# A change to a kernel

A Trainium2 kernel in raw Bass. Each change is traced through the code before it is run; then its result is given, and at the end why.

## The inputs

From the reference program:

~~~python
D_MODEL = 1024
BATCH = 1
SEQ = 256
DEPTH = 1
MEM_LEN = 256
DA_HEADS = 8
DA_HEAD_DIM = 64
DA_QK = DA_HEADS * 2 * DA_HEAD_DIM
DA_V = DA_HEADS * 2 * DA_HEAD_DIM
Q_BLOCK = 128
SSD_EXPAND = 2
SSD_INNER = SSD_EXPAND * D_MODEL
SSD_HEAD_DIM = 64
SSD_HEADS = SSD_INNER // SSD_HEAD_DIM
SSD_GROUPS = 4
SSD_HEADS_PER_GROUP = SSD_HEADS // SSD_GROUPS
SSD_STATE = 128
SSD_CONV = 4
SSD_CHUNK = 128
SSD_CONV_DIM = SSD_INNER + 2 * SSD_GROUPS * SSD_STATE
XA_HEADS = 4
XA_HEAD_DIM = D_MODEL // XA_HEADS
D_FF = 2816
N_BRANCH = 2
IN_SIZES = (DA_QK, DA_QK, DA_V, SSD_INNER, SSD_CONV_DIM, SSD_HEADS, N_BRANCH * D_MODEL)
IN_WIDTH = DA_QK + DA_QK + DA_V + SSD_INNER + SSD_CONV_DIM + SSD_HEADS + N_BRANCH * D_MODEL
NORM_EPS = 1e-6
SUBLN_EPS = 1e-5
HY_WIDTH = 512
HY_ORDER = 2
SHORT_CONV = 3
FILTER_EMB = 33
FILTER_HIDDEN = 64
DECAY_TARGET = 1e-2
FAST_DECAY = 0.3
SLOW_DECAY = 1.5
MIN_DECAY = math.log(DECAY_TARGET) / SLOW_DECAY
MLA_HEADS = 8
QK_NOPE = 64
V_DIM = 64
def setup_inputs(seed=0):
    out = dict(first_inputs(seed))
    for name, value in second_inputs(seed + 1).items():
        if name != "x":
            out[name + "_2"] = value
    return out
def setup_inputs(seed=0):
    import zlib
    import numpy as np
    out = dict(_drawn_inputs(seed))
    spreads = {}
    factors = {'ffn1_pre_g': 3.074,
     'ffn1_post_g': 4.753,
     'mix_post_g': 4.131,
     'b_gate': 8.0,
     'da_lambda_q1': 8.0,
     'da_subln_g': 6.563,
     'ssd_conv_b': 4.035,
     'ssd_norm_g': 5.479,
     'xa_pre_g': 4.973,
     'xa_post_g': 4.904,
     'mem_norm_g': 3.29,
     'ffn2_pre_g': 7.162,
     'ffn2_post_g': 8.0,
     'g_norm_2': 8.0,
     'b_gate_2': 21.402,
     'b_short_2': 8.0,
     'b_f1_2': 8.0,
     'freq_1_2': 8.0,
     'b_f2_2': 8.0,
     'freq_2_2': 8.0,
     'hy_bias_2': 5.097,
     'g_cq_2': 64.0,
     'w_uq_2': 3.772,
     'g_ckv_2': 64.0,
     'g_qn_2': 64.0,
     'g_kn_2': 64.0}
    for name, (base, spread) in spreads.items():
        noise = np.random.default_rng([zlib.crc32(name.encode()), seed]).standard_normal(out[name].shape)
        drawn = base * np.exp(spread * noise) if base else spread * noise
        out[name] = __import__('jax').numpy.asarray(drawn.astype(out[name].dtype))
    for name, factor in factors.items():
        out[name] = (out[name] * factor).astype(out[name].dtype)
    return out
~~~

## The kernel

This version passes the check below. Parts that the changes do not touch are left out, as marked.

~~~python
import math
from contextlib import ExitStack
import numpy as np
import concourse.bass as bass
from concourse import mybir
F32 = mybir.dt.float32
F32R = mybir.dt.float32r
I32 = mybir.dt.int32
ALU = mybir.AluOpType
ACT = mybir.ActivationFunctionType
AX = mybir.AxisListType
P = 128
SEQ = 256
TOK = SEQ // P
D = 1024
KD = D // P
D_FF = 2816
FF_TILES = D_FF // P
# ... lines 19 to 21 left out
DA_DIM = 64
# ... lines 23 to 25 left out
SSD_CONV = 4
XBC = 3072
XA_HEADS = 4
XA_DIM = 256
LAM_INIT = 0.8 - 0.6 * math.exp(-0.3 * 0)
HY = 512
HY_TILES = HY // P
# ... lines 33 to 36 left out
QK_DIM = QK_NOPE + QK_ROPE
Q_LORA, KV_LORA = 384, 256
# ... lines 39 to 43 left out
BLOCK = 2048
RING = 3
STAGES = 3
TURN = 3
assert RING == STAGES == TURN
PAIRS = FF_TILES // 2
PAIR_TURNS = PAIRS - 2
# ... lines 51 to 54 left out
    def add(stage, w, cols, kt=KD, row=0):
# ... lines 56 to 62 left out
    def plain(stage, w, at, n, width=256, kt=KD):
# ... lines 64 to 92 left out
def up_at(n, j):
    return FIRST[f"ffn{n}"] + (j if j < 2 else 2 + 3 * (j // 2 - 1) + 2 * (j % 2))
def down_at(n, c):
    return FIRST[f"ffn{n}"] + (3 * c + 3 if c < PAIRS - 1 else 3 * PAIRS - 1)
BLOCKS = weight_blocks()
NBLOCK = len(BLOCKS)
assert NBLOCK % RING == 0
FIRST = {}
# ... lines 101 to 145 left out
def program(nc, a, out):
    with ExitStack() as ctx:
        def sb(name, shape, dt=F32, scope=ctx):
            return scope.enter_context(nc.sbuf_tensor("sb_" + name, shape, dt))
        sems = {}
        def S(name):
            if name not in sems:
                sems[name] = ctx.enter_context(nc.semaphore("s_" + name))
            return sems[name]
        w_raw = [sb(f"w_raw{i}", [P, BLOCK]) for i in range(RING)]
        w_hi = [sb(f"w_hi{i}", [P, BLOCK], F32R) for i in range(STAGES)]
        w_lo = [sb(f"w_lo{i}", [P, BLOCK], F32R) for i in range(STAGES)]
# ... lines 158 to 175 left out
        def col(name, i=0, n=1):
            at = COLS[name][0] + i
            return cols[:, at:at + n]
# ... lines 179 to 217 left out
        ssd_conv = place(60, "ssd_conv", [P, 2, 2, SEQ])
# ... lines 219 to 253 left out
        xa_q = place(16, "xa_q", [P, KD, SEQ])
# ... lines 255 to 272 left out
        gate2 = place(0, "gate2", [P, 16, SEQ])
        z_hy = place(16, "z_hy", [P, HY_TILES, SEQ])
# ... lines 275 to 279 left out
        ckv = place(35, "ckv", [P, TOK, KV_LORA])
# ... lines 281 to 304 left out
        banks = [ctx.enter_context(nc.psum_tensor(f"bank{i}", [P, 512], F32)) for i in range(8)]
        block_done, w_hi_in, w_lo_in = S("block_done"), S("w_hi_in"), S("w_lo_in")
# ... lines 307 to 309 left out
        fills = {}
        used = [0] * 8
        filled = [0] * 8
        def full(eng, key, turn=0):
            bank, _, n, b = fills[key]
            if b is None:
                eng.wait_ge(bank_full[bank], n)
            else:
                eng.wait_ge(block_done, b + 1 + TURN * turn)
            return banks[bank]
        def read(ins, key):
            ins.then_inc(bank_read[fills[key][0]], 1)
        def wait_read(eng, key, turn=0):
            eng.wait_ge(bank_read[fills[key][0]], fills[key][1] + turn)
        block = ctx.enter_context(nc.Block())
        @block.tensor
        def _(pe):
# ... lines 327 to 340 left out
            def ends(ins, key):
                ins.then_inc(bank_full[fills[key][0]], 1)
# ... lines 343 to 348 left out
            def weights(b, kt, width):
                pe.wait_ge(w_lo_in, b + 1)
# ... lines 351 to 361 left out
            def feature_block(key, b, tiles, a_hi, a_lo, kt=KD, width=256, bank=None, at=0, last=True, ready=None):
                pe.wait_ge(w_lo_in, b + 1)
# ... lines 364 to 369 left out
            def token_block(key, b, width, a_hi, a_lo, bank=None, ready=None):
                hi, lo = weights(b, KD, width)
                o = claim(key, b % 3 if bank is None else bank, b)
                for t in range(TOK):
                    c = slice(t * P, (t + 1) * P)
# ... lines 375 to 393 left out
            def stay_warm(a, b, times):
                for _ in range(times):
                    pe.matmul(banks[7][:], a, b, start=True, stop=True)
# ... lines 397 to 410 left out
            def ffn_part(n, norm):
                f = ffn[n]
                def up_block(j, turn=None):
                    b = up_at(n, j)
# ... lines 415 to 417 left out
                    pe.wait_ge(w_lo_in, b + 1 + TURN * turn)
                    o = claim_turns([f"up{n}.{j + 2 * i}" for i in range(PAIR_TURNS)], b % 3, b, turn)
                    feature_products(o, b, 2, hT_hi, hT_lo).then_inc(block_done, 1)
                def down_block(c, turn=0):
                    b = down_at(n, c)
                    pe.wait_ge(w_lo_in, b + 1 + TURN * turn)
                    hi, lo = halves(b, 2, D)
                    pe.wait_ge(S("ffn_lo"), FF_TILES * (n - 1) + 2 * c + 2 + 2 * turn)
                    for k in range(2):
                        for i in range(4):
                            t, h = slice(i // 2 * P, (i // 2 + 1) * P), slice(i % 2 * 512, (i % 2 + 1) * 512)
                            mm = product(o[i][:], f["hi"][:, k, t], f["lo"][:, k, t], hi[:, k, h], lo[:, k, h],
# ... lines 430 to 437 stand in the diff
                up_block(3)
                with pe.Fori(0, PAIR_TURNS) as turn:
# ... lines 440 to 446 left out
                down_block(PAIRS - 1)
# ... lines 448 to 452 left out
            for i in range(8):
                if i < 4:
                    feature_block(f"kv{i}", FIRST["xa_kv"] + i, 2, mem_hi, mem_lo, ready=None if i else norm_done(1))
                else:
                    token_block(f"kv{i}", FIRST["xa_kv"] + i, 256, mem_hi, mem_lo)
# ... lines 458 to 473 left out
            xbc, qkv, zb, gb = FIRST["xbc"], FIRST["qkv"], FIRST["z"], FIRST["gate"]
            def xbc_turn(i):
                pe.wait_ge(S("xbc_silu"), i + 1)
# ... lines 477 to 484 left out
            for i in range(12):
                feature_block(f"xbc{i}", xbc + i, 2, hT_hi, hT_lo)
# ... lines 487 to 564 left out
            for i in range(16):
                if i < 8:
                    token_block(f"z{i}", zb + i, 256, hT_hi, hT_lo)
                    if i == 0:
                        for j in range(12):
                            wait_read(pe, f"qkv{j}")
# ... lines 571 to 743 left out
            uq, ukv = FIRST["uq"], FIRST["ukv"]
# ... lines 745 to 853 left out
        def _(act):
            rounded = [0]
            def round_block(b, turn=0):
                act.wait_ge(w_landed[b % RING], 16 * (b // RING + 1 + turn))
                if b >= STAGES:
                    act.wait_ge(block_done, b - STAGES + 1 + TURN * turn)
                act.activation(w_hi[b % STAGES][:], w_raw[b % RING][:], ACT.Copy).then_inc(w_hi_in, 1)
# ... lines 861 to 864 left out
            def after(b):
                round_to(b + 1 + STAGES)
# ... lines 867 to 872 left out
            def norm_high(n, gain, hi):
                for kp in range(KD // 2):
                    o = full(act, f"norm{n}.{kp}")
                    for kk in range(2):
                        k = 2 * kp + kk
                        ins = act.activation(hi[:, k, :], o[:, kk * SEQ:(kk + 1) * SEQ], ACT.Copy, scale=col(gain, k))
# ... lines 879 to 883 left out
            def ffn_part(n):
# ... lines 885 to 890 left out
                def high(j, turn=0):
                    if j >= 2:
                        act.wait_ge(block_done, down_at(n, j // 2 - 1) + 1 + TURN * turn)
                    wait_read(act, f"up{n}.{j}", turn)
                    act.activation(f["hi"][:, j % 2, :], f["act"][:, j % 2, :], ACT.Copy).then_inc(S("ffn_hi"), 1)
                for j in range(2):
                    gate(j)
                    after(up_at(n, j))
                    high(j)
                gate(2)
                after(up_at(n, 2))
                after(down_at(n, 0))
                high(2)
                gate(3)
                after(up_at(n, 3))
# ... lines 906 to 909 left out
                with act.Fori(0, PAIR_TURNS) as turn:
                    b = up_at(n, 4) + STAGES
# ... lines 912 to 918 left out
                rounded[0] += TURN * PAIR_TURNS
                if n == 1:
# ... lines 921 to 927 stand in the diff
                        wait_read(act, f"down{n}.{i}")
                    if i:
# ... lines 930 to 935 stand in the diff
                    act.wait_ge(S("post_ssq"), POST_SSQ[i_post - 1] + i)
                    for t in range(TOK):
                        ins = act.activation(post_tmp[:, t * 256:(t + 1) * 256], o[:, t * 256:(t + 1) * 256], ACT.Square,
                                             accum_out=post_ssq[:, t, i:i + 1])
                    ins.then_inc(S("post_ssq"), 1)
                    after(FIRST[stage] + i)
                    if between:
                        between(i)
# ... lines 944 to 950 left out
            round_to(STAGES)
# ... lines 952 to 957 left out
            for i in range(8):
# ... lines 959 to 966 left out
                after(FIRST["xa_kv"] + i)
# ... lines 968 to 973 left out
            after(FIRST["dt"])
            act.activation(ssd_eA[:], row("ssd_A_log"), ACT.Exp).then_inc(S("dt_exp"), 1)
            def time_step(part):
# ... lines 977 to 980 left out
                    act.wait_ge(S("dt_one"), 1)
                    act.activation(ssd_dtt[:, 4], ssd_dtt[:, 3], ACT.Ln).then_inc(S("dt_ln"), 1)
# ... lines 983 to 989 stand in the diff
                after(FIRST["xbc"] + i)
                if i in (2, 4, 6):
                    time_step(i // 2 - 1)
                if 1 <= i <= 10:
                    o = full(act, f"xT{i - 1}")
# ... lines 995 to 999 left out
            for i in range(12):
                o = full(act, f"qkv{i}")
                h = i % 4
                if i < 8:
                    copy(f"qkv{i}", (da_q if i < 4 else da_k)[:, 2 * h:2 * h + 2, :], two(o))
                else:
                    copy(f"qkv{i}", da_v[:, :, h * 256:(h + 1) * 256], two(o))
                after(FIRST["qkv"] + i)
# ... lines 1008 to 1024 left out
            def da_exps(h):
# ... lines 1026 to 1028 left out
                for j in range(2):
                    for q in range(2):
                        c = slice(0, P) if q == 0 else slice(P, P + SEQ)
                        ins = act.activation(da_p[:, j, c], da_s[:, j, c], ACT.Exp, bias=da_st[:, 1, 2 * j + q:2 * j + q + 1],
                                             scale=DA_DIM ** -0.5, accum_out=da_st[:, 2, 2 * j + q:2 * j + q + 1])
# ... lines 1034 to 1047 left out
            def y_high(kp):
                o = full(act, f"yT{kp}")
                for i in range(2):
                    k = 2 * kp + i
                    ins = act.activation(y_columns(k)[0][:, k % 8, :], o[:, i * SEQ:(i + 1) * SEQ], ACT.Copy,
                                         scale=col("ssd_norm_g", k))
# ... lines 1054 to 1114 left out
            def mix_between(i):
# ... lines 1116 to 1118 left out
            def taps(i):
# ... lines 1120 to 1133 left out
            def xa_exps(h):
# ... lines 1135 to 1138 left out
                for q in range(2):
                    ins = act.activation(xa_p[:, h % 2, q, :], o[:, q * SEQ:(q + 1) * SEQ], ACT.Exp, bias=xa_st[:, 1, q:q + 1],
                                         scale=XA_DIM ** -0.5, accum_out=xa_st[:, 2, q:q + 1])
# ... lines 1142 to 1193 left out
            for t in range(TOK):
                if t == 0:
                    wait_read(act, "cq0")
                    wait_read(act, "ckv")
# ... lines 1198 to 1206 left out
            for i in range(4):
# ... lines 1208 to 1210 left out
                if i == 2:
                    for k in range(5):
# ... lines 1213 to 1215 left out
                        act.activation(dst, o[:, k % 2 * SEQ:(k % 2 + 1) * SEQ], ACT.Copy, scale=g).then_inc(S("c_hi"), 1)
# ... lines 1217 to 1231 left out
            def centre_tap(i):
                o = full(act, f"hy{i}")
                for c in range(2):
                    ch = 2 * i + c
                    act.activation(hyF[:, ch, :], o[:, c * SEQ:(c + 1) * SEQ], ACT.Identity, scale=col("w_short_2", 3 * ch + 1),
                                   bias=col("b_short_2", ch)).then_inc(S("hy_mid"), 1)
# ... lines 1238 to 1245 left out
            for i in range(6):
# ... lines 1247 to 1249 left out
                after(FIRST["hy"] + i)
            hyena_rows(0)
            def mla_exps(h):
                act.wait_ge(S("m_max"), h + 1)
                o = banks[fills[f"ms{h}"][0]]
                if h >= 2:
                    full(act, f"mPT{h - 2}")
                for q in range(2):
                    ins = act.activation(m_p[:, h % 2, q, :], o[:, q * SEQ:(q + 1) * SEQ], ACT.Exp, bias=m_st[:, 1, q:q + 1],
                                         scale=QK_DIM ** -0.5, accum_out=m_st[:, 2, q:q + 1])
                read(ins, f"ms{h}")
            for i in range(MLA_HEADS + 2):
                if i < 8:
                    o = full(act, f"gg{i}")
                    for c in range(2):
                        ins = act.activation(gate2[:, 2 * i + c, :], o[:, c * SEQ:(c + 1) * SEQ], ACT.Identity,
                                             bias=col("b_gate_2", 2 * i + c))
# ... lines 1267 to 1284 left out
                after(FIRST["gate2"] + i)
                if i >= 8:
                    for j in range(8):
                        wait_read(act, f"gg{j}")
                    c = slice(8 * (i - 8), 8 * (i - 7))
                    act.activation(gate2[:, c, :], gate2[:, c, :], ACT.Sigmoid).then_inc(S("gate2"), 1)
            for i in range(4):
                act.wait_ge(S("fin"), i + 1)
                act.activation(hT_hi[:, 2 * i:2 * i + 2, :], mg2[:, 2 * i:2 * i + 2, :], ACT.Copy).then_inc(S("fin_hi"), 1)
                if i == 0:
                    after(FIRST["at_out"])
            after(NBLOCK - 1)
        @block.vector
        def _(dve):
            step = [0]
            def link(ins):
                step[0] += 1
                ins.then_inc(S("vector_step"), 1)
                dve.wait_ge(S("vector_step"), step[0])
# ... lines 1304 to 1309 stand in the diff
                v, h, q = (newton[:, i, 0:n] for i in range(3))
                link(ts(v, sums, 1.0 / width, eps, ALU.mult, ALU.add))
                link(ts(dst.bitcast(I32), v.bitcast(I32), -0.5, float(0x5F3759DF), ALU.mult, ALU.add))
# ... lines 1313 to 1317 left out
                link(ts(q, h, 0.375, 1.25, ALU.mult, ALU.add))
                link(tt(q, q, h, ALU.mult))
                link(stt(dst, q, 1.875, dst, ALU.add, ALU.mult))
            def norm_rows(n, src, dst, junk):
# ... lines 1322 to 1325 left out
                for t in range(TOK):
                    ts(dst[:, t, :], src[:, t, :], rstd[:, t:t + 1], None, ALU.mult).then_inc(S("xn_ready"), 1)
            def norm_low(n, gain, hi, lo):
                for kp in range(KD // 2):
                    dve.wait_ge(S("norm_hi"), 4 * n + kp + 1)
                    o = banks[fills[f"norm{n}.{kp}"][0]]
                    for kk in range(2):
                        k = 2 * kp + kk
                        ins = stt(lo[:, k, :], o[:, kk * SEQ:(kk + 1) * SEQ], col(gain, k), f32(hi[:, k, :]),
                                  ALU.mult, ALU.subtract)
                    read(ins, f"norm{n}.{kp}")
# ... lines 1337 to 1359 stand in the diff
                dve.wait_ge(S("post_g_in"), 16 * (i_post + 1))
                for i in (2, 3, 0, 1):
                    t, h = i // 2, slice(i % 2 * 512, (i % 2 + 1) * 512)
                    key = f"down{n}.{i}"
                    o = full(dve, key)
                    if t == 0:
                        dve.wait_ge(S("post_ssq"), POST_SSQ[i_post] - 3 + i)
                    read(stt(f["xn"][:, t, h], o[:], 0.5, post_g[:, h], ALU.mult, ALU.mult), key)
# ... lines 1368 to 1373 stand in the diff
                    wait_read(dve, key)
# ... lines 1375 to 1381 stand in the diff
                    o = banks[fills[f"{key}{i}"][0]]
# ... lines 1383 to 1416 stand in the diff
                        if c == 0 or j < taps - 1:
                            link(ins)
                read(ins, key)
            def time_step(part):
                e, u, ln, c5 = ssd_dtt[:, 2], ssd_dtt[:, 3], ssd_dtt[:, 4], ssd_dtt[:, 5]
                if part == 0:
# ... lines 1423 to 1427 left out
                    link(ts(ssd_dtt[:, 1], ssd_dtt[:, 0], -1.0, None, ALU.mult))
                    tt(ssd_dtt[:, 1], ssd_dtt[:, 1], ssd_dtt[:, 0], ALU.min).then_inc(S("dt_abs"), 1)
                elif part == 1:
                    dve.wait_ge(S("dt_exp"), 2)
                    ts(u, e, 1.0, None, ALU.add).then_inc(S("dt_one"), 1)
                    dve.wait_ge(S("dt_one"), 1)
                    link(ts(c5, u, -1.0, None, ALU.add))
                    link(tt(c5, e, c5, ALU.subtract))
# ... lines 1436 to 1443 left out
                else:
                    dve.wait_ge(S("ssd_A"), 2)
# ... lines 1446 to 1454 stand in the diff
                tt(ssd_xdt[:].rearrange("p (h d) -> p h d", d=64), ssd_y[:, c, :].rearrange("p (h d) -> p h d", d=64),
                   each(ssd_dt[:, c, :], 64), ALU.mult).then_inc(S("ssd_xdt"), 1)
# ... lines 1457 to 1477 left out
                    link(tt(ys, ys, ssd_t[:], ALU.add))
            for i in range(10):
# ... lines 1480 to 1485 stand in the diff
               each(ssd_decay[:], 64), ALU.mult).then_inc(S("ssd_xdd"), 1)
            dve.wait_ge(S("ssd_ecs"), 1)
            for i in range(1, 10):
# ... lines 1489 to 1499 left out
                if i <= 8:
                    for q in range(2):
                        wait_read(dve, f"seg{u}.{q}")
                        tt(ssd_M[:, q, :].rearrange("p (h l) -> p h l", h=4), ssd_L[:, q, :].rearrange("p (h l) -> p h l", h=4),
# ... lines 1504 to 1509 stand in the diff
            ts(sub_g[:], col("da_subln_g"), 1.0 - LAM_INIT, None, ALU.mult).then_inc(S("sub_g"), 1)
            dve.wait_ge(S("lam_exp"), 1)
            link(tt(da_lam[:, 0:1], da_lam[:, 3:4], da_lam[:, 2:3], ALU.subtract))
            link(ts(da_lam[:, 0:1], da_lam[:, 0:1], -LAM_INIT, None, ALU.add))
            def da_max(h):
# ... lines 1515 to 1523 left out
                ts(da_st[:, 1, :], da_st[:, 0, :], -DA_DIM ** -0.5, None, ALU.mult).then_inc(S("da_max"), 1)
            def da_probs(h):
                dve.wait_ge(S("da_exp"), 4 * h + 4)
                link(dve.reciprocal(da_st[:, 3, :], da_st[:, 2, :]))
                link(ts(da_st[:, 3, 2:4], da_st[:, 3, 2:4], da_lam[:, 0:1], None, ALU.mult))
                if h:
                    full(dve, f"daT{h - 1}")
                for q in range(2):
                    c = slice(0, P) if q == 0 else slice(P, P + SEQ)
                    link(ts(da_P[:, c], da_p[:, 0, c], da_st[:, 3, q:q + 1], None, ALU.mult))
                    stt(da_P[:, c], da_p[:, 1, c], da_st[:, 3, 2 + q:3 + q], da_P[:, c], ALU.mult, ALU.add)\
                        .then_inc(S("da_P"), 1)
            def gate_bias(i):
                o = full(dve, f"gate{i}")
                for c in range(2):
                    ins = ts(mix_gate[:, 2 * i + c, :], o[:, c * SEQ:(c + 1) * SEQ], col("b_gate", 2 * i + c), None, ALU.add)
                read(ins, f"gate{i}")
            def y_low(kp):
                dve.wait_ge(S("y_hi"), Y_TURNS.index(kp) + 1)
                o = banks[fills[f"yT{kp}"][0]]
                for i in range(2):
                    k = 2 * kp + i
                    hi, lo = (hT_hi, hT_lo) if k < 8 else (y2_hi, y2_lo)
                    ins = stt(lo[:, k % 8, :], o[:, i * SEQ:(i + 1) * SEQ], col("ssd_norm_g", k), f32(hi[:, k % 8, :]),
                              ALU.mult, ALU.subtract)
                read(ins, f"yT{kp}")
            for i in range(16):
# ... lines 1551 to 1555 left out
                if i >= 13:
                    y_low(i - 9)
# ... lines 1558 to 1563 stand in the diff
                        tt(ssd_y[:, t, :], ssd_y[:, t, :], ssd_z[:, t, :], ALU.mult).then_inc(S("ssd_yg"), 1)
                if i == 11:
                    dve.wait_ge(S("ssd_ssq"), TOK * SSD_GROUPS)
                    inverse_root(rstd[:, 0:8], ssd_ssq[:].rearrange("p t g -> p (t g)"), 8, SSD_INNER // SSD_GROUPS, SUB_EPS)
                    for t in range(TOK):
                        for g in range(SSD_GROUPS):
                            c = slice(g * 512, (g + 1) * 512)
                            ts(ssd_y[:, t, c], ssd_y[:, t, c], rstd[:, 4 * t + g:4 * t + g + 1], None, ALU.mult)\
# ... lines 1572 to 1581 left out
                tt(oh, oh, each(rstd[:, t * DA_HEADS:(t + 1) * DA_HEADS], P), ALU.mult).then_inc(S("da_on"), 1)
            dve.wait_ge(S("mix_gate"), 1)
# ... lines 1584 to 1589 stand in the diff
                        o = banks[fills[f"oT{hp}"][0]]
                        c = slice(2 * hp, 2 * hp + 2)
                        read(stt(o_lo[:, c, :], two(o), sub_g[:, 0:1], f32(o_hi[:, c, :]), ALU.mult, ALU.subtract), f"oT{hp}")
# ... lines 1593 to 1595 left out
            def hidden_arg(i):
                arg, turns, r = hid[:, 2 * i, :], fil_t[:, 0, :], fil_t[:, 1, :]
                o = full(dve, f"hid{i}")
                bias, freq = fcols[:, 2 * i:2 * i + 1], fcols[:, 2 * i + 1:2 * i + 2]
                read(ts(arg, o[0:FILTER_HIDDEN, 0:SEQ], bias, freq, ALU.add, ALU.mult), f"hid{i}")
                wait_read(dve, f"hid{i}")
                link(ts(turns, arg, 1.0 / (2 * math.pi), ROUND, ALU.mult, ALU.add))
                link(ts(turns, turns, -ROUND, None, ALU.add))
# ... lines 1604 to 1606 left out
                ts(arg, r, PI_BELOW, -PI_BELOW, ALU.min, ALU.max).then_inc(S("hid_arg"), 1)
            for i, c in enumerate(MIXED):
# ... lines 1609 to 1612 left out
                read(tt(mix_gate[:, c, :], branch, mix_gate[:, c, :], ALU.mult), key)
                wait_read(dve, key)
# ... lines 1615 to 1626 stand in the diff
                o = full(dve, key)
                link(dve.tensor_reduce(st[:, 0, :], two(o), AX.X, ALU.max))
                ts(st[:, 1, :], st[:, 0, :], -scale, None, ALU.mult).then_inc(S(sem), 1)
            def softmax_scale(key, st, p, sem):
                wait_read(dve, key)
                link(dve.reciprocal(st[:, 3, :], st[:, 2, :]))
                for q in range(2):
                    ts(p[:, q, :], p[:, q, :], st[:, 3, q:q + 1], None, ALU.mult).then_inc(S(sem), 1)
            def filter_decay():
                for i in range(8):
                    wait_read(dve, f"taps{i}")
# ... lines 1638 to 1650 left out
            def xa_low(h):
                dve.wait_ge(S("xo_hi"), h + 1)
                o = banks[fills[f"xao{h}"][0]]
# ... lines 1654 to 1680 stand in the diff
                hi, lo, g = (cq_hi[:, k, :], cq_lo[:, k, :], col("g_cq_2", k)) if k < 3 else \
                    (ckv_hi[:, k - 3, :], ckv_lo[:, k - 3, :], col("g_ckv_2", k - 3))
# ... lines 1683 to 1688 stand in the diff
                n = TOK * MLA_HEADS
                sq = msq[:].rearrange("p t h d -> p (t h) d")
# ... lines 1691 to 1696 left out
            def head_turn(s):
                for t in range(TOK):
# ... lines 1699 to 1706 left out
                    link(tt(a1, parts[0], parts[1], ALU.subtract))
# ... lines 1708 to 1711 left out
            def centred_conv(i):
                key = f"hy{i}"
                dve.wait_ge(S("hy_mid"), 2 * i + 2)
                o = banks[fills[key][0]]
                for c in range(2):
                    ch = 2 * i + c
                    u, v = o[:, c * SEQ:(c + 1) * SEQ], hyF[:, ch, :]
                    link(stt(v[:, 1:SEQ], u[:, 0:SEQ - 1], col("w_short_2", 3 * ch), v[:, 1:SEQ], ALU.mult, ALU.add))
                    ins = stt(v[:, 0:SEQ - 1], u[:, 1:SEQ], col("w_short_2", 3 * ch + 2), v[:, 0:SEQ - 1], ALU.mult, ALU.add)
                read(ins, key)
# ... lines 1722 to 1729 stand in the diff
            wait_read(dve, "cq1")
            for t in range(TOK):
# ... lines 1732 to 1744 stand in the diff
                wait_read(dve, f"hy{i}")
            def hyena_product(n, f):
# ... lines 1747 to 1756 left out
                tt(kr, kr, yt[:, 0, :], ALU.subtract).then_inc(S("hy_yf"), 1)
# ... lines 1758 to 1767 left out
            def at_low(c):
                dve.wait_ge(S("at_hi"), c + 1)
                tt(at_lo[:, c, :], z_at[:, c, :], f32(at_hi[:, c, :]), ALU.subtract).then_inc(S("at_lo"), 1)
            def fin_low(i):
                dve.wait_ge(S("fin_hi"), i + 1)
                tt(hT_lo[:, 2 * i:2 * i + 2, :], mg2[:, 2 * i:2 * i + 2, :], f32(hT_hi[:, 2 * i:2 * i + 2, :]), ALU.subtract)\
                    .then_inc(S("fin_lo"), 1)
            def wide_gate(i, first):
                for p in range(2):
# ... lines 1777 to 1779 left out
                    m, g = mg2[:, k:k + 2, :], gate2[:, (0 if first else 8) + k:(0 if first else 8) + k + 2, :]
# ... lines 1781 to 1788 left out
            for i in range(MLA_HEADS + 2):
# ... lines 1790 to 1792 left out
                    read(tt(z_at[:, c, :], o[:, 0:SEQ], z_at[:, c, :], ALU.mult), f"mo{c}")
                if i < MLA_HEADS:
# ... lines 1795 to 1800 stand in the diff
                    hyena_gate(i // 4)
                elif i == 3:
                    link(tt(hyF[:, 8:12, :], hyF[:, 8:12, :], z_hy[:], ALU.mult))
                if i == 6:
                    for j in range(HY_TILES):
                        dve.wait_ge(S("hy_hi"), j + 1)
                        tt(hy_lo[:, j, :], hyF[:, j, :], f32(hy_hi[:, j, :]), ALU.subtract).then_inc(S("hy_lo"), 1)
                if i == 8:
                    dve.wait_ge(S("gate2"), 1)
                if i >= 8:
                    wide_gate(i - 8, True)
            dve.wait_ge(S("gate2"), 2)
            for i in range(2):
                for p in range(2):
# ... lines 1815 to 1839 stand in the diff
            for b in range(RING):
# ... lines 1841 to 1847 stand in the diff
            with sp.Fori(2, NBLOCK // RING) as turn:
                for i in range(RING):
                    sp.wait_ge(w_lo_in, (turn - 1) * RING + i + 1)
                    sp.dma_start(w_raw[i][:], a["w"][bass.ds(turn * RING + i, 1)].rearrange("b p c -> p (b c)"))\
                        .then_inc(w_landed[i], 16)
            for i in range(4):
                sp.wait_ge(S("out_ready"), i + 1)
                c = slice(i * 256, (i + 1) * 256)
                sp.dma_start(out.rearrange("(t p) d -> p t d", p=P)[:, :, c], x[:, :, c]).then_inc(S("out_in"), 16)
            sp.wait_ge(S("out_in"), 64)
def kernel(**inputs):
# ... lines 1859 to 1862 left out
    stream = np.zeros((NBLOCK, P, BLOCK), np.float32)
    for n, (_, w, first, kt, columns) in enumerate(BLOCKS):
        rows = given[w][0][first:first + kt * P].reshape(kt, P, -1).transpose(1, 0, 2)
        width = sum(c for _, c in columns)
# ... lines 1867 to 1890 left out
~~~

## The check

Each version is built for the chip and then run in the instruction-level simulator with its race detector on. The run must end, and the outputs must be finite and agree with the reference within bounds. A version can fail by a data race, a semaphore race, a deadlock, NaN or inf, wrong values, a read of memory that it has not written, or a refusal by the build. The simulator fills memory that was never written with NaN and refuses most reads of bytes that still belong to an earlier tile.

## Change 1, to the kernel above

~~~diff
--- before.py
+++ after.py
@@ -430,8 +430,6 @@
                                          c == 0 and k == 0, c == PAIRS - 1 and k == 1)
                     mm.then_inc(block_done, 1)
                 for j in range(3):
-                    if n == 1 and j < 2:
-                        pe.wait_ge(S("first_lo"), j + 1)
                     up_block(j)
                 o = [claim(f"down{n}.{i}", 3 + i, down_at(n, PAIRS - 1)) for i in range(4)]
                 down_block(0)
@@ -921,7 +919,6 @@
                     norm_high(1, "mem_norm_g", mem_hi)
                 else:
                     spectrum(3)
-                after(down_at(n, PAIRS - 1))
                 for i in range(4):
                     o = full(act, f"down{n}.{i}")
                     if i >= 2:
@@ -930,6 +927,7 @@
                         act.wait_ge(S("post_ssq"), (0 if n == 1 else POST_SSQ[2]) + i)
                     act.activation(f["junk"][:], o[:], ACT.Square, accum_out=post_ssq[:, i // 2, i % 2:i % 2 + 1])\
                        .then_inc(S("post_ssq"), 1)
+                after(down_at(n, PAIRS - 1))
             def out_part(stage, key, i_post, between=None):
                 for i in range(4):
                     o = full(act, f"{key}{i}")
@@ -983,7 +981,17 @@
                 else:
                     act.wait_ge(S("ssd_A"), 2)
                     act.activation(ssd_A_hi[:], ssd_A[:], ACT.Copy).then_inc(S("ssd_A_hi"), 1)
+            def last_tap(i):
+                o = full(act, f"xbc{i}")
+                if i >= 2:
+                    act.wait_ge(S("xbc_silu"), i - 1)
+                for c in range(2):
+                    ch = 2 * i + c
+                    act.activation(ssd_conv[:, i % 2, c, :], o[:, c * SEQ:(c + 1) * SEQ], ACT.Identity,
+                                   scale=col("ssd_conv_w", SSD_CONV * ch + SSD_CONV - 1),
+                                   bias=col("ssd_conv_b", ch)).then_inc(S("conv_tap"), 1)
             for i in range(12):
+                last_tap(i)
                 wait_read(act, f"xbc{i}")
                 dst = ssd_xF[:, i % 2] if i < 8 else (ssd_bF if i < 10 else ssd_cF)[:, 2 * (i % 2):2 * (i % 2) + 2]
                 act.activation(dst, ssd_conv[:, i % 2], ACT.Silu).then_inc(S("xbc_silu"), 1)
@@ -1304,6 +1312,16 @@
             ts, tt, stt = dve.tensor_scalar, dve.tensor_tensor, dve.scalar_tensor_tensor
             def f32(t):
                 return t.bitcast(F32)
+            lowered = [0]
+            def low_block(b, turn=0):
+                dve.wait_ge(w_hi_in, b + 1 + TURN * turn)
+                tt(w_lo[b % STAGES][:], w_raw[b % RING][:], f32(w_hi[b % STAGES][:]), ALU.subtract).then_inc(w_lo_in, 1)
+            def low_to(n):
+                for b in range(lowered[0], min(n, NBLOCK)):
+                    low_block(b)
+                lowered[0] = max(lowered[0], min(n, NBLOCK))
+            def low_after(b):
+                low_to(b + 1 + STAGES)
             def two(bank):
                 return bank[:].rearrange("p (t c) -> p t c", t=2)
             def inverse_root(dst, sums, n, width, eps):
@@ -1337,23 +1355,28 @@
             def ffn_part(n):
                 f = ffn[n]
                 done = FF_TILES * (n - 1)
-                def hidden_tile(j, turn=0):
+                def hidden_tile(j, between, turn=0):
                     dve.wait_ge(S("ffn_gate"), done + j + 1 + 2 * turn)
                     if j >= 2:
                         dve.wait_ge(S("ffn_lo"), done + j - 1 + 2 * turn)
                     o = banks[fills[f"up{n}.{j}"][0]]
                     read(tt(f["act"][:, j % 2, :], o[:, SEQ:2 * SEQ], f["gate"][:, j % 2, :], ALU.mult), f"up{n}.{j}")
+                    for b in between:
+                        low_block(b, turn)
                     dve.wait_ge(S("ffn_hi"), done + j + 1 + 2 * turn)
                     tt(f["lo"][:, j % 2, :], f["act"][:, j % 2, :], f32(f["hi"][:, j % 2, :]), ALU.subtract)\
                         .then_inc(S("ffn_lo"), 1)
-                for j in range(4):
-                    hidden_tile(j)
+                b = lowered[0]
+                assert b == up_at(n, 0) + STAGES
+                for j, between in enumerate([[b], [b + 1], [b + 2, b + 3], [b + 4]]):
+                    hidden_tile(j, between)
                 if n == 1:
                     dve.wait_ge(S("mem_in"), 16)
                     norm_rows(1, mem_xn, mem_xn, f["xn"])
                 with dve.Fori(0, PAIR_TURNS) as turn:
-                    hidden_tile(4, turn)
-                    hidden_tile(5, turn)
+                    hidden_tile(4, [b + 5, b + 6], turn)
+                    hidden_tile(5, [b + 7], turn)
+                lowered[0] += 5 + TURN * PAIR_TURNS
                 if n == 1:
                     norm_low(1, "mem_norm_g", mem_hi, mem_lo)
                 i_post = 0 if n == 1 else 3
@@ -1368,6 +1391,7 @@
                 dve.wait_ge(S("post_ssq"), POST_SSQ[i_post])
                 link(tt(post_sum[:], post_ssq[:, :, 0], post_ssq[:, :, 1], ALU.add))
                 residual(i_post, [f"down{n}.{i}" for i in range(4)], f["xn"])
+                low_after(down_at(n, PAIRS - 1))
             def residual(i_post, keys, y):
                 inverse_root(rstd[:, 2:4], post_sum[:], 2, D, EPS)
                 for key in keys:
@@ -1375,7 +1399,7 @@
                 for t in range(TOK):
                     stt(x[:, t, :], y[:, t, :], rstd[:, 2 + t:3 + t], x[:, t, :], ALU.mult, ALU.add).then_inc(S("x_ready"), 1)
                 dve.wait_ge(S("x_ready"), X_READY[i_post])
-            def out_part(key, i_post, between=None):
+            def out_part(stage, key, i_post, between=None):
                 dve.wait_ge(S("post_g_in"), 16 * (i_post + 1))
                 for i in range(4):
                     dve.wait_ge(S("post_ssq"), POST_SSQ[i_post - 1] + i + 1)
@@ -1383,34 +1407,36 @@
                     c = slice(i * 256, (i + 1) * 256)
                     g = post_g[:, c].unsqueeze(1).to_broadcast([P, TOK, 256])
                     read(tt(mg_T[:, :, c], two(o), g, ALU.mult), f"{key}{i}")
+                    if i < 3:
+                        low_after(FIRST[stage] + i)
                     if between:
                         between(i)
                 link(dve.tensor_reduce(post_sum[:], post_ssq[:], AX.X, ALU.add))
                 residual(i_post, [f"{key}{i}" for i in range(4)], mg_T)
+                low_after(FIRST[stage] + 3)
             def each(src, reps):
                 return src.unsqueeze(2).to_broadcast([P, src.shape[1], reps])
             dve.memset(zeros[:], 0.0).then_inc(S("zeros"), 1)
             dve.wait_ge(S("x_in"), 16)
             norm_rows(0, x, ffn[1]["xn"], ffn[1]["xn"])
-            def first_low(b):
-                dve.wait_ge(w_hi_in, b + 1)
-                h = slice(BLOCK // 2, BLOCK)
-                tt(w_lo[b][:, h], w_raw[b][:, h], f32(w_hi[b][:, h]), ALU.subtract).then_inc(S("first_lo"), 1)
-            first_low(0)
+            low_to(1)
             dve.wait_ge(S("cols_in"), 16)
             norm_low(0, "ffn1_pre_g", hT_hi, hT_lo)
-            first_low(1)
+            low_to(STAGES)
             ffn_part(1)
+            low_after(FIRST["xa_kv"])
             norm_rows(2, x, mix_xn, mix_xn)
+            low_after(FIRST["xa_kv"] + 4)
             norm_low(2, "mix_pre_g", hT_hi, hT_lo)
+            low_after(FIRST["dt"])
             dve.wait_ge(S("small_in"), 48)
             def causal_conv(i):
                 key, dst, taps = f"xbc{i}", ssd_conv[:, i % 2], SSD_CONV
-                o = full(dve, key)
+                o = banks[fills[key][0]]
                 for c in range(2):
                     ch = 2 * i + c
                     u, v = o[:, c * SEQ:(c + 1) * SEQ], dst[:, c, :]
-                    link(ts(v, u, col("ssd_conv_w", taps * ch + taps - 1), col("ssd_conv_b", ch), ALU.mult, ALU.add))
+                    dve.wait_ge(S("conv_tap"), 2 * i + c + 1)
                     for j in range(1, taps):
                         ins = stt(v[:, j:SEQ], u[:, 0:SEQ - j], col("ssd_conv_w", taps * ch + taps - 1 - j), v[:, j:SEQ],
                                   ALU.mult, ALU.add)
@@ -1446,9 +1472,8 @@
                     dve.wait_ge(S("ssd_A_hi"), 1)
                     link(tt(ssd_A_lo[:], ssd_A[:], f32(ssd_A_hi[:]), ALU.subtract))
             for i in range(12):
-                if i >= 2:
-                    dve.wait_ge(S("xbc_silu"), i - 1)
                 causal_conv(i)
+                low_after(FIRST["xbc"] + i)
                 if i % 2 and i < 8:
                     time_step(i // 2)
             def ssd_inputs(c):
@@ -1480,6 +1505,7 @@
                 wait_read(dve, f"xT{i}")
             ssd_inputs(0)
             ssd_steps(0)
+            low_after(FIRST["qkv"])
             dve.wait_ge(S("ssd_xdt"), 1)
             wait_read(dve, "sums")
             tt(ssd_xdd[:].rearrange("p (h d) -> p h d", d=64), ssd_xdt[:].rearrange("p (h d) -> p h d", d=64),
@@ -1504,6 +1530,8 @@
                            ssd_cb[:].unsqueeze(1).to_broadcast([P, 4, P]), ALU.mult).then_inc(S("ssd_M"), 1)
                     if u < 7:
                         ssd_steps(u + 1)
+                low_after(FIRST["qkv"] + i)
+            low_after(FIRST["qkv"] + 11)
             for j in range(2):
                 dve.tensor_tensor_reduce(da_junk2[:, j, :], row(f"da_lambda_q{j + 1}"), row(f"da_lambda_k{j + 1}"), 1.0, 0.0,
                                          ALU.mult, ALU.add, da_lam[:, j:j + 1]).then_inc(S("lam_dot"), 1)
@@ -1558,6 +1586,7 @@
                 if i % 2 == 0:
                     da_max(i // 2)
                     da_probs(i // 2)
+                low_after(FIRST["z"] + i)
                 if i == 8:
                     for t in range(TOK):
                         dve.wait_ge(S("z_silu"), t + 1)
@@ -1584,6 +1613,7 @@
             for i in range(8):
                 o = full(dve, f"ssd{i}")
                 read(tt(mg[:, i, :], o[:, 0:SEQ], mix_gate[:, 8 + i, :], ALU.mult), f"ssd{i}")
+                low_after(FIRST["ssd_out"] + i)
                 if i == 4:
                     for hp in range(4):
                         dve.wait_ge(S("o_hi"), hp + 1)
@@ -1615,12 +1645,15 @@
                 tt(mg[:, c, :], mg[:, c, :], mix_gate[:, c, :], ALU.add).then_inc(S("mixed"), 1)
                 dve.wait_ge(S("mixed_hi"), i + 1)
                 tt(mixed_lo[:, c, :], mg[:, c, :], f32(mixed_hi[:, c, :]), ALU.subtract).then_inc(S("mixed_lo"), 1)
+                if i < 3:
+                    low_after(FIRST["attn_out"] + i)
                 if i == 2:
                     hidden_arg(0)
+            low_after(FIRST["attn_out"] + 3)
             def mix_between(i):
                 if i == 0:
                     hidden_arg(1)
-            out_part("mix", 1, mix_between)
+            out_part("mix_out", "mix", 1, mix_between)
             norm_rows(3, x, xa_xn, xa_xn)
             norm_low(3, "xa_pre_g", hT_hi, hT_lo)
             def softmax_max(key, st, scale, sem):
@@ -1654,27 +1687,31 @@
                 read(tt(xa_lo[:, 2 * h:2 * h + 2, :], two(o), f32(xa_hi[:, 2 * h:2 * h + 2, :]), ALU.subtract), f"xao{h}")
             filter_decay()
             for i in range(1, XA_HEADS):
+                low_after(FIRST["xa_q"] + i - 1)
                 if i >= 3:
                     xa_low(i - 3)
                 xa_max(i - 1)
                 xa_scale(i - 1)
             xa_max(3)
             xa_low(1)
+            low_after(FIRST["xa_q"] + 3)
             xa_scale(3)
             xa_low(2)
             xa_low(3)
-            out_part("xo", 2)
+            out_part("xa_o", "xo", 2)
             norm_rows(4, x, ffn[2]["xn"], ffn[2]["xn"])
             norm_low(4, "ffn2_pre_g", hT_hi, hT_lo)
             ffn_part(2)
             norm_rows(5, x, sec_xn, sec_xn)
             norm_low(5, "g_norm_2", hT_hi, hT_lo)
+            low_after(FIRST["ckv"])
             dve.wait_ge(S("c_ssq"), 4)
             inverse_root(rstd[:, 4:6], c_ssq[:, 0, :], 2, Q_LORA, EPS)
             inverse_root(rstd[:, 6:8], c_ssq[:, 1, :], 2, KV_LORA, EPS)
             for t in range(TOK):
                 ts(cq[:, t, :], cq[:, t, :], rstd[:, 4 + t:5 + t], None, ALU.mult).then_inc(S("c_ready"), 1)
                 ts(ckv[:, t, :], ckv[:, t, :], rstd[:, 6 + t:7 + t], None, ALU.mult).then_inc(S("c_ready"), 1)
+            low_after(FIRST["z_hy"] + 2)
             for k in range(5):
                 dve.wait_ge(S("c_hi"), min(2 * (k // 2) + 2, 5))
                 o = banks[fills[f"cT{k // 2}"][0]]
@@ -1683,6 +1720,7 @@
                 ins = stt(lo, o[:, k % 2 * SEQ:(k % 2 + 1) * SEQ], g, f32(hi), ALU.mult, ALU.subtract)
                 if k % 2 or k == 4:
                     read(ins, f"cT{k // 2}")
+            low_after(FIRST["z_hy"] + 3)
             dve.wait_ge(S("rope_in"), 16)
             def head_norm(s):
                 r = mq[:, s].rearrange("p t h d -> p (t h) d")
@@ -1722,8 +1760,10 @@
             for t in range(TOK):
                 wait_read(dve, f"uq0.{t}.0")
                 wait_read(dve, f"uq1.{t}.0")
+            low_after(FIRST["uq"] + 1)
             head_norm(0)
             head_turn(0)
+            low_after(FIRST["ukv"])
             for t in range(TOK):
                 for h in (0, 512):
                     wait_read(dve, f"ukv.{t}.{h}")
@@ -1732,13 +1772,16 @@
                 ins = dve.tensor_copy(mq[:, 1, t, :, QK_NOPE:],
                                       k_rope[:, t, :].unsqueeze(1).to_broadcast([P, MLA_HEADS, QK_ROPE]))
             link(ins)
-            centred_conv(0)
-            centred_conv(1)
+            for i in range(2):
+                centred_conv(i)
+                low_after(FIRST["hy"] + i)
             head_norm(1)
             centred_conv(2)
+            low_after(FIRST["hy"] + 2)
             head_turn(1)
             for i in range(3, 6):
                 centred_conv(i)
+                low_after(FIRST["hy"] + i)
             for j in range(8):
                 wait_read(dve, f"spec{j}")
             for i in range(6):
@@ -1795,6 +1838,7 @@
                     softmax_rows(i)
                 if i >= 3 and i % 2:
                     at_low(c)
+                low_after(FIRST["gate2"] + i)
                 if i in (0, 1, 4, 5):
                     hyena_product(i // 4, i % 4)
                 elif i in (2, 6):
@@ -1815,25 +1859,14 @@
                     wait_read(dve, f"hyo{i}.{p}")
             for i in range(2):
                 wide_gate(i, False)
+                if i == 0:
+                    low_to(NBLOCK - 1)
             fin_low(3)
+            low_to(NBLOCK)
             for i in range(4):
                 o = full(dve, f"out{i}")
                 c = slice(i * 256, (i + 1) * 256)
                 tt(x[:, :, c], two(o), x[:, :, c], ALU.add).then_inc(S("out_ready"), 1)
-        @block.gpsimd
-        def _(pool):
-            def low_half(b, slot, stage):
-                pool.wait_ge(w_hi_in, b + 1)
-                pool.tensor_tensor(w_lo[stage][:], w_raw[slot][:], w_hi[stage][:].bitcast(F32), ALU.subtract)\
-                    .then_inc(w_lo_in, 1)
-            h = slice(0, BLOCK // 2)
-            for b in range(2):
-                pool.wait_ge(w_hi_in, b + 1)
-                pool.tensor_tensor(w_lo[b][:, h], w_raw[b][:, h], w_hi[b][:, h].bitcast(F32), ALU.subtract).then_inc(w_lo_in, 1)
-            low_half(2, 2, 2)
-            with pool.Fori(1, NBLOCK // RING) as turn:
-                for i in range(RING):
-                    low_half(turn * RING + i, i, i)
         @block.sync
         def _(sp):
             sp.dma_start(x[:], a["x"].rearrange("(t p) d -> p t d", p=P)).then_inc(S("x_in"), 16)
@@ -1841,7 +1874,6 @@
                 sp.dma_start(w_raw[b][:], a["w"][b]).then_inc(w_landed[b], 16)
             for i in range(2):
                 sp.wait_ge(w_lo_in, i + 1)
-                sp.wait_ge(S("first_lo"), i + 1)
                 sp.dma_start(w_raw[i][:], a["w"][RING + i]).then_inc(w_landed[i], 16)
             sp.wait_ge(w_lo_in, RING)
             sp.dma_start(w_raw[2][:], a["w"][RING + 2]).then_inc(w_landed[2], 16)
~~~

### Trace

1. The diff, hunk by hunk.
 - PE: the `first_lo` wait before `up_block(0)` and `up_block(1)` goes.
 - ACT: `after(down_at(n, PAIRS - 1))` moves behind the four Square passes.
 - ACT: new `last_tap(i)` reads the bank of `xbc{i}`, writes `ssd_conv[:, i % 2, c, :]` and raises new semaphore `conv_tap`; it is called before each Silu.
 - DVE: new `low_block`, `low_to`, `low_after` write `w_lo` and raise `w_lo_in`.
 - DVE FFN: `hidden_tile` gets `between` blocks; `lowered` is advanced.
 - DVE `out_part` gets `stage` and lowerings; `first_low` goes.
 - DVE `causal_conv`: `full` becomes a bare bank lookup, the first `ts` tap becomes a wait on `conv_tap`, and the `xbc_silu` wait goes.
 - Many `low_after` calls are added through the DVE program.
 - The GpSimd block goes; SP loses its `first_lo` wait.

2. Removed waits. Does anything still name `first_lo`? Its printed waits on PE and SP and its increment on DVE go together. Formerly `w_lo_in` covered half of blocks 0 and 1; now `low_block` writes the whole `w_lo[b % STAGES]` before its increment. PE's `pe.wait_ge(w_lo_in, b + 1)` therefore covers both halves.

3. Slot reuse in `low_block`. For b = 3 it writes `w_lo[0]`, which PE read for block 0. DVE waits `w_hi_in >= 4`; ACT raises that only after `block_done >= b - STAGES + 1 = 1`. PE has finished block 0. The raw slot is reloaded by SP only after `w_lo_in`, which follows `w_hi_in`, so both readers are finished. The same arithmetic holds for a middle block and for the last, because TURN = RING = 3. The tile operands are F32, F32R bitcast to F32 and, for the output `w_lo`, F32R, in SBUF, which DVE may read and write.

4. FFN numbering. With F = `FIRST`, `up_at` gives 0, 1, 2, 4, 5, 7 for j = 0 to 5, and `down_at` gives 3, 6, ..., 32. The assert needs `lowered = F + 3`. For FFN 1, `low_to(STAGES)` gives 3. For FFN 2, `low_after(FIRST[stage] + 3)` gives xa_o + 7, which is F + 3 if ffn2 follows four xa_o blocks; the order of the list is left out.
 The head lowers F+3; F+4; F+5 and F+6; F+7. The loop lowers F+8, F+9, F+10 on turn 0 and F+32, F+33, F+34 on turn 8. The update 5 + 27 gives F + 35, and `low_after(F + 32)` lowers F+35. No block is skipped or doubled.

5. Can the FFN head deadlock? Tile 0: DVE multiplies, then waits `w_hi_in` for F+3. ACT does `gate(0)`, then `after(up_at(n, 0))`, which rounds F+3 once PE has finished up0; only then `high(0)`. That wait is met. Tile 2: F+6 needs down0 done, which needs `ffn_lo` 2 from tiles 0 and 1 and `w_lo` of F+3, all earlier on DVE. Tile 3: F+7 needs up3, whose block F+4 was lowered in tile 1. The ACT loop body is left out, but `b = up_at(n, 4) + STAGES` starts at F+8, as DVE does.

6. The moved `after(down_at(...))`. DVE's drain of the down banks waits `post_ssq` from ACT, and DVE lowers again only after `residual`. ACT now squares first and rounds afterwards, so rounding does not stand before what DVE awaits. No cycle appears there.

7. `out_part`. DVE waits `post_ssq` i + 1, reads the bank, then wants block FIRST+i+3 rounded. ACT raises `post_ssq` and then calls `after(FIRST[stage] + i)`. The order agrees. Other spread calls follow consumers of the same block in the printed lines; some ACT `after` calls are left out and give no verdict.

8. `ssd_conv` reuse. Trip 0: `last_tap(0)` writes slot 0 after `full(act, "xbc0")`. Trip 2: it waits `xbc_silu >= 1`, so Silu 0 has read slot 0. Trip 11: it waits 10, so Silu 9 is finished. DVE's writes to the slot come before `read`, and Silu waits `wait_read(act, f"xbc{i}")`. Does DVE see the tap? `conv_tap` rises per c, and DVE waits 2i + c + 1: 1 and 2 on trip 0, 23 and 24 on trip 11. The SBUF bytes of each half are ordered.

9. The PSUM side of the same code. Bank `xbc{i}` holds both halves: `o[:, c * SEQ:(c + 1) * SEQ]` with c = 0 and 1, 2 x 256 fp32 = 2 KiB, one bank on all 128 partitions. ACT issues tap c = 0, which raises `conv_tap` to 1, then tap c = 1 with no wait between them. DVE at c = 0 is released by `dve.wait_ge(S("conv_tap"), 2 * i + c + 1)`, i.e. 1, and starts `stt(v[:, j:SEQ], u[:, 0:SEQ - j], ...)` reading `u = o[:, 0:256]`. At that moment ACT reads `o[:, 256:512]` of the same bank and the same quadrants.
 Is there any line that orders ACT's second tap against DVE's first three taps? DVE's `conv_tap` 2 wait comes only after its c = 0 taps; ACT waits on DVE only at `wait_read`, after both taps. Nothing orders them.

10. Do two reads of disjoint columns matter? The Trainium skill's PSUM page says that ScalarE and VectorE on one bank and quadrant at once collide, reads against reads included and disjoint columns too, and that the readers mostly get wrong data. `centred_conv`, by contrast, waits `dve.wait_ge(S("hy_mid"), 2 * i + 2)`, both taps of its bank, before it touches that bank. The new wait releases DVE one activation too early, on each of 12 trips.

11. Remaining places. `last_tap` takes `scale` and `bias` as [P, 1] columns, legal for ACT. PE's bank for `xbc{i}` is freed by DVE's `read` on the last tap, after `conv_tap` 2i + 2, so ACT's reads are finished too. `low_to(NBLOCK - 1)` precedes `fin_low(3)` and `low_to(NBLOCK)` follows it; ACT's `fin` order is partly left out.

12. Weighing. The stream rework holds as far as it is printed, with some residual risk of a cycle through unseen ACT lines. The unordered ACT and DVE reads of one PSUM bank in `causal_conv` recur on each trip, with ACT's second tap free to run exactly when DVE begins. The forecast is that a PSUM bank conflict is reported first, at `xbc0`.

Verdict before the run: it fails with a data race (chance of passing: 8 in 100).

### Result

The version failed with a data race.

~~~text
PsumBankConflict: PSUM bank conflict (core 0): DVE READ(bank0) and the earlier Activation READ(bank0) both use PSUM bank 0, partitions 0-31, and nothing orders them: the earlier instruction is Activation instruction #140 and engine DVE is only synchronized with Activation instructions through #139.
Prior Instruction I-7296 : ACT Activation out=[dt.float32@sb_ssd_conv_set+256:[[1024, 128], [1, 256]]] in=[dt.float32@bank0_set+256:[[512, 128], [1, 256]], dt.float32@sb_cols_set+162:[[270, 128], [1, 1]], dt.float32@sb_cols_set+72:[[270, 128], [1, 1]], 0] func=ActivationFunctionType.Identity  update:S[s_conv_tap]++1
Current Instruction I-8660 : DVE TensorScalarPtr wait:S[s_conv_tap]>=1 out=[dt.float32@sb_ssd_conv_set+1:[[1024, 128], [1, 255]]] in=[dt.float32@bank0_set:[[512, 128], [1, 255]], dt.float32@sb_cols_set+67:[[270, 128], [1, 1]], dt.float32@sb_ssd_conv_set+1:[[1024, 128], [1, 255]]] op0=AluOpType.mult reverse0=False op1=AluOpType.add reverse1=False apply_transpose=False is_tensor_scalar_addr=False is_scalar_tensor_tensor=True is_tensor_tensor_scan=False negate_second_output=False  update:S[s_vector_step]++1
~~~

## Trying a fix

Steps 9 and 10 found this fault: `I-7296` is `last_tap(0)`'s second Activation, #140, reading `bank0` at +256; `I-8660` is DVE's first tap, released at `s_conv_tap` >= 1, hence synchronized only through #139. `causal_conv` must wait for both, as `centred_conv` does.

~~~diff
--- before.py
+++ after.py
@@ -1437,5 +1437,5 @@
                     ch = 2 * i + c
                     u, v = o[:, c * SEQ:(c + 1) * SEQ], dst[:, c, :]
-                    dve.wait_ge(S("conv_tap"), 2 * i + c + 1)
+                    dve.wait_ge(S("conv_tap"), 2 * i + 2)
                     for j in range(1, taps):
                         ins = stt(v[:, j:SEQ], u[:, 0:SEQ - j], col("ssd_conv_w", taps * ch + taps - 1 - j), v[:, j:SEQ],
~~~

DVE now reads the bank of `xbc{i}` only after both activations: counts 2, 4, up to 24, and 24 are raised over 12 trips. ACT's two taps need nothing from DVE in the same trip, so no cycle arises, and trip i + 1 raises `conv_tap` only after `wait_read` on trip i. The risk left is a deadlock between the many `low_after` calls and ACT rounding in left-out lines, which the early stop would have hidden. Chance of passing: 77 in 100.

The patched version deadlocked.

~~~text
DeadlockException: Deadlock detected!
simulate(): machine quiescent with 21 timeline(s) still parked — deadlock:
  core 0 I-10284: parked on SemWait { wait: SyncWait { sync_type: semaphore, id: 101, ant_name: Some("s_w_hi_in"), wait_mode: sem_ge_imm, wait_value: Some(165), wait_reg: None }, receive_overhead_ns: 7 }
  core 0 I-10286: parked on DeviceAcquire { device: Engine { engine: DVE, component: WAIT_STAGE }, role: OTHER, parts: DeviceParts { mask: 65535, mode: 0 } }
  core 0 I-10288: parked on DeviceAcquire { device: Engine { engine: DVE, component: WAIT_STAGE }, role: OTHER, parts: DeviceParts { mask: 65535, mode: 0 } }
  core 0 I-10290: parked on DeviceAcquire { device: Engine { engine: DVE, component: WAIT_STAGE }, role: OTHER, parts: DeviceParts { mask: 65535, mode: 0 } }
[cut]
~~~

### A second try, on top of the first

The run shows the first fault gone; a deadlock it hid now appears. `s_w_hi_in` >= 165 is `low_block(164)`, DVE's awaited block; the message is cut, so ACT's and PE's parked waits are unseen. From the stage widths `FIRST["gate2"]` is likely 155, so 164 belongs to `low_after(FIRST["gate2"] + 6)`. The change put that call before `hyena_gate(1)` and the `hy_lo` work. ACT's trip 6 likely awaits that gate for `hy_hi` before its own `after`, which rounds 164. The lowering must follow the trip's products. The same slip shows in `low_to(NBLOCK - 1)`: ACT's `after(FIRST["at_out"])` likely stops at 168, and ACT then awaits `fin` 3 from `wide_gate(1, False)`, while DVE awaits 169. `low_after(FIRST["at_out"])` asks for exactly what ACT has rounded.

~~~diff
--- before.py
+++ after.py
@@ -1839,5 +1839,4 @@
                 if i >= 3 and i % 2:
                     at_low(c)
-                low_after(FIRST["gate2"] + i)
                 if i in (0, 1, 4, 5):
                     hyena_product(i // 4, i % 4)
@@ -1854,4 +1853,5 @@
                 if i >= 8:
                     wide_gate(i - 8, True)
+                low_after(FIRST["gate2"] + i)
             dve.wait_ge(S("gate2"), 2)
             for i in range(2):
@@ -1861,5 +1861,5 @@
                 wide_gate(i, False)
                 if i == 0:
-                    low_to(NBLOCK - 1)
+                    low_after(FIRST["at_out"])
             fin_low(3)
             low_to(NBLOCK)
~~~

Each trip now delivers its products before DVE waits for rounding, and three blocks stay lowered ahead, so PE's gate blocks should not starve. After `wide_gate(0, False)` DVE waits only for what ACT rounds after `fin` 1; `low_to(NBLOCK)` takes the rest after `fin_low(3)`. The new risk is a PE wait, in left-out lines, for a block that the later call lowers too late. The block numbers rest on left-out stages, so the odds are good but not high. Chance of passing: 70 in 100.

The patched version passed the check.

The passing run shows that every wait now ends; the patched version was not run on a chip. It cures both faults and keeps the lowering on DVE. It gives up the overlap of ACT's second tap with DVE's first taps and makes each `low_after(FIRST["gate2"] + i)` call later in its trip. The block numbers, ACT's wait before `hy_hi` and the stop at 168 were guesses at left-out lines. The `at_out` hunk was not tested alone and is not proven.

## Why change 1 failed

The rule is from the Trainium skill's PSUM page: two engines must not use one bank and quadrant at once, reads against reads included. Earlier DVE computed every tap itself, and ACT touched the slot only after `wait_read`. A chip would be harmed where the two overlap: the page reports `PSUM_COLLISION` and mostly wrong data for ScalarE-read with VectorE-read.

The second rule: a wait in an in-order queue must not precede work that its signaller awaits before it signals. GpSimd's own queue kept lowering apart from DVE's products.

The trace in hindsight. Step 9 decided the first result, and step 10 supplied the rule.

Step 7 is false in "Other spread calls follow consumers of the same block in the printed lines": `low_after(FIRST["xa_kv"])` stands between `ffn_part(1)` and `norm_rows(2, x, mix_xn, mix_xn)`, with no DVE consumer of `xa_kv` before it. The call for `gate2` in the MLA loop has none either, and it stood ahead of the Hyena products.

Step 11 is false in "ACT's `fin` order is partly left out": ACT's loop of four `fin` waits, with `after(FIRST["at_out"])` at i = 0, is printed. The increments of `fin` are what no printed line shows.

Step 6 is too broad in "DVE's drain of the down banks waits `post_ssq` from ACT": that wait stands under `if t == 0:`, so it covers only down banks 0 and 1. For banks 2 and 3 ACT waits for DVE's read, under `if i >= 2:`. No cycle follows from this.

Step 12's residual risk of a cycle was real: the race had stopped the run in the first xbc trip, and the deadlock showed once it was cured.

To carry over. When a PSUM drain is split between ScalarE and VectorE, check that every access by one engine is ordered against every access by the other to the same bank and quadrant, even where the two read disjoint columns. When work with its own waits moves into another engine's queue, check at each place what that engine still owes to the one it waits for.
